# A change to a kernel

A Trainium2 kernel in Tile. Each change is traced through the code before it is run; then its result is given, and at the end why.

## The inputs

From the reference program:

~~~python
D_MODEL = 1024
BATCH = 1
SEQ = 512
DEPTH = 1
D_MIX = D_MODEL
D_ATTN = D_MIX // 2
D_LRU = D_MIX - D_ATTN
HEAD_DIM = 64
N_ATTN_HEADS = D_ATTN // HEAD_DIM
N_LRU_BLOCKS = 8
LRU_BLOCK = D_LRU // N_LRU_BLOCKS
CONV_WIDTH = 4
RG_C = 8.0
MOBA_BLOCK = 256
MOBA_TOPK = 3
Q_CHUNK = 32
D_IN = 4 * D_ATTN + 2 * D_LRU
EPS = 1e-6
kernel_name = "hybrid_moba_rglru_adaln"
_drawn_inputs = setup_inputs
def setup_inputs(seed: int = 0) -> dict:
    key = jax.random.key(seed)
    ks = jax.random.split(key, 20)
    f32 = jnp.float32
    L = DEPTH
    nrm = lambda k, shape, s: jax.random.normal(k, shape, f32) * s
    u = jax.random.uniform(ks[13], (L, D_LRU), f32, 0.9, 0.999)
    a0 = u ** (1.0 / RG_C)
    return {
        "x": jax.random.normal(ks[0], (BATCH, SEQ, D_MODEL), f32),
        "c": jax.random.normal(ks[1], (BATCH, D_MODEL), f32),
        "norm_w": 1.0 + nrm(ks[2], (L, D_MODEL), 0.05),
        "ada_w": nrm(ks[3], (L, D_MODEL, 3 * D_MODEL), D_MODEL ** -0.5),
        "ada_b": nrm(ks[4], (L, 3 * D_MODEL), 0.01),
        "w_in": nrm(ks[5], (L, D_MODEL, D_IN), D_MODEL ** -0.5),
        "conv_w": nrm(ks[6], (L, CONV_WIDTH, D_LRU), CONV_WIDTH ** -0.5),
        "conv_b": nrm(ks[7], (L, D_LRU), 0.01),
        "rg_a_w": nrm(ks[8], (L, N_LRU_BLOCKS, LRU_BLOCK, LRU_BLOCK), LRU_BLOCK ** -0.5),
        "rg_a_b": nrm(ks[9], (L, D_LRU), 0.01),
        "rg_x_w": nrm(ks[10], (L, N_LRU_BLOCKS, LRU_BLOCK, LRU_BLOCK), LRU_BLOCK ** -0.5),
        "rg_x_b": nrm(ks[11], (L, D_LRU), 0.01),
        "rg_lambda": jnp.log(a0) - jnp.log1p(-a0),
        "attn_out_norm_w": 1.0 + nrm(ks[14], (L, D_ATTN), 0.05),
        "lru_out_norm_w": 1.0 + nrm(ks[15], (L, D_LRU), 0.05),
        "w_out": nrm(ks[16], (L, D_MIX, D_MODEL), D_MIX ** -0.5),
        "final_norm_w": 1.0 + nrm(ks[17], (D_MODEL,), 0.05),
    }
def setup_inputs(seed=0):
    import zlib
    import numpy as np
    out = dict(_drawn_inputs(seed))
    spreads = {}
    factors = {'ada_b': 4.631,
     'conv_b': 8.0,
     'rg_a_b': 59.939,
     'rg_x_b': 23.333,
     'attn_out_norm_w': 3.379,
     'lru_out_norm_w': 3.894}
    for name, (base, spread) in spreads.items():
        noise = np.random.default_rng([zlib.crc32(name.encode()), seed]).standard_normal(out[name].shape)
        drawn = base * np.exp(spread * noise) if base else spread * noise
        out[name] = __import__('jax').numpy.asarray(drawn.astype(out[name].dtype))
    for name, factor in factors.items():
        out[name] = (out[name] * factor).astype(out[name].dtype)
    return out
~~~

## The kernel

This version passes the check below.

~~~python
from contextlib import ExitStack
import numpy as np
import concourse.bass as bass
import concourse.tile as tile
from concourse import mybir
from concourse._compat import with_exitstack
from concourse.masks import make_identity
F32 = mybir.dt.float32
F32R = mybir.dt.float32r
AF = mybir.ActivationFunctionType
OP = mybir.AluOpType
AX = mybir.AxisListType
P = 128
S = 512
D = 1024
KT = D // P
NT = S // P
HD = 64
EPS = 1e-6
NEG = -3e38
FIRST = [8, 9, 10, 11, 0, 4, 16]
REST = [17, 18, 19, 1, 5, 12, 20, 21, 13, 22, 23, 2, 6, 14, 3, 7, 15]
_V = [("c", 8), ("nw", 8), ("bsh", 8), ("bsc", 8), ("cw", 16), ("cb", 4), ("ba", 4), ("bx", 4),
      ("lam", 4), ("wa", 4), ("wl", 4)]
VOFF, NV = {}, 0
for _n, _w in _V:
    VOFF[_n] = (NV, NV + _w)
    NV += _w
@with_exitstack
def hybrid_kernel(ctx, tc, x, vecs, ada_ss, ada_g, bgate, w1, wt, gw, w_out, fnw, out):
    nc = tc.nc
    V, A, G, T = nc.vector, nc.scalar, nc.gpsimd, nc.tensor
    nosync = mybir.DependencyInfo(mybir.DependencyClass.NoSync, mybir.DependencyReason.DATA)
    cp = ctx.enter_context(tc.tile_pool(name="cp", bufs=1))
    sb = ctx.enter_context(tc.tile_pool(name="sb", bufs=2))
    pp = ctx.enter_context(tc.tile_pool(name="pp", bufs=2, space=bass.MemoryType.PSUM))
    ph = ctx.enter_context(ExitStack())
    late = {"pool": ph.enter_context(tc.tile_pool(name="first", bufs=2))}
    LATE = ("ada", "p0", "p1", "p2", "p3", "zs", "t0h", "t0l", "t1h", "t1l", "t2h", "t2l", "t3")
    BUFS = {"raw": 3, "wh": 3, "wl": 3, "ada": 7, "h": 8, "qk": 6, "zs": 2, "p0": 2, "p1": 2, "p2": 2, "p3": 2, "p8": 5, "junk": 1, "tmp": 4,
            "t0h": 2, "t0l": 2, "t1h": 2, "t1l": 2, "t2h": 2, "t2l": 2, "t3": 2}
    cnt = [0]
    def st(shape, tag, dt=F32):
        cnt[0] += 1
        return (late["pool"] if tag in LATE else sb).tile(shape, dt, tag=tag, bufs=BUFS[tag], name=f"{tag}_{cnt[0]}")
    def ps(tag, shape=(P, S)):
        cnt[0] += 1
        return pp.tile(list(shape), F32, tag=tag, bufs=2, name=f"ps_{tag}_{cnt[0]}")
    def const(shape, name, dt=F32):
        return cp.tile(shape, dt, tag=name, name=name)
    runs = {"set": None, "now": [], "before": []}
    def act(o, i, f, group=None, **kw):
        ins = A.activation(o, i, f, **kw)
        if group is not None:
            if runs["set"] != group:
                if runs["now"]:
                    runs["before"] = runs["now"]
                runs["set"], runs["now"] = group, []
            for b in runs["before"]:
                tc.add_manual_dep(ins.ins, b.ins.name, nosync, reason="activation table")
            runs["now"].append(ins)
        return ins
    def f32(ap):
        return ap.bitcast(F32)
    def sub_lo(eng, o, full, hi):
        eng.tensor_tensor(o, full, f32(hi), op=OP.subtract)
    vec = const([P, NV], "vec")
    nc.sync.dma_start(vec, vecs)
    def vc(name, i=None, n=1):
        a, b = VOFF[name]
        return vec[:, a:b] if i is None else vec[:, a + i:a + i + n]
    ident = const([P, P], "ident")
    make_identity(nc, ident)
    ones = const([P, P], "ones")
    G.memset(ones, 1.0)
    eps = const([P, 1], "eps")
    G.memset(eps, EPS)
    mhalf = const([P, NT], "mhalf")
    G.memset(mhalf, -0.5)
    DW = 512
    dist = const([P, DW], "dist")
    G.iota(dist, pattern=[[8, DW]], base=-8 * 384, channel_multiplier=-8, allow_small_or_imprecise_dtypes=True)
    G.affine_select(dist, dist, pattern=[[-1, DW]], base=384, channel_multiplier=1,
                    compare_op=OP.is_ge, fill=NEG)
    sc = const([P, KT], "sc")
    act(sc, vc("c"), AF.Sigmoid, "sigmoid")
    V.tensor_tensor(sc, sc, vc("c"), op=OP.mult)
    mb = const([P, KT, 2], "mb")
    V.tensor_copy(mb[:, :, 0], vc("bsh"))
    V.scalar_tensor_tensor(mb[:, :, 1], vc("bsc"), 1.0, vc("nw"), op0=OP.add, op1=OP.mult)
    whalf = const([P, 2, 4], "whalf")
    V.tensor_scalar(whalf[:, 0], vc("wa"), 0.5, None, op0=OP.mult)
    V.tensor_scalar(whalf[:, 1], vc("wl"), 0.5, None, op0=OP.mult)
    ada_t = {}
    def load_ada(j):
        ada_t[j] = []
        for h in range(2):
            t = st([P, 4, 2 * P], "ada")
            nc.sync.dma_start(t, ada_ss[j, h])
            ada_t[j].append(t)
    w1raw = {}
    def load_w1(k):
        w1raw[k] = st([P, 7 * P], "raw")
        nc.sync.dma_start(w1raw[k], w1[k])
    xs = []
    for t in range(NT):
        xt = st([P, D], "qk")
        nc.sync.dma_start(xt, x[t * P:(t + 1) * P])
        xs.append(xt)
    load_ada(0)
    load_w1(0)
    load_ada(1)
    load_w1(1)
    load_ada(2)
    load_w1(2)
    xT = [st([P, 4, S], "p8") for _ in range(2)]
    ss = const([P, NT], "ss")
    act(ss[:, 0:1], eps, AF.Sqrt, "sqrt")
    warm = ps("pt", (P, NT, P))
    for i in range(32):
        T.transpose(warm[:, i % NT], ident, ident)
    for t in range(NT):
        junk = st([P, D], "wl")
        act(junk, xs[t], AF.Square, accum_out=ss[:, t:t + 1])
        act(ss[:, t:t + 1], ss[:, t:t + 1], AF.Sqrt, "sqrt", scale=1.0 / D, bias=eps)
        V.reciprocal(ss[:, t:t + 1], ss[:, t:t + 1])
        V.tensor_scalar(xs[t], xs[t], ss[:, t:t + 1], None, op0=OP.mult)
        for h in range(2):
            b = ps(("acc", "pv", "s", "pt")[t], (P, 4, P))
            for i in range(4):
                T.transpose(b[:, i], xs[t][:, (4 * h + i) * P:(4 * h + i + 1) * P], ident)
            dst = xT[h][:, :, t * P:(t + 1) * P]
            if h == 0:
                act(dst, b, AF.Copy)
            else:
                V.tensor_copy(dst, b)
    hh, hl = {}, {}
    hiT = [st([P, 2, S], "h", F32R) for _ in range(4)]
    loT = [st([P, 2, S], "h", F32R) for _ in range(4)]
    AB = const([P, KT, 2], "AB")
    pv4 = [ps("acc"), ps("acc"), ps("pv"), ps("pv")]
    pq0, pk0, pxl0 = ps("s"), ps("s"), ps("pt")
    def modulate(j):
        acc = st([P, 2, 2 * P], "tmp")
        for k in range(KT):
            src = ada_t[j][k // 4][:, k % 4]
            o = acc[:, k % 2]
            if k < 2:
                V.tensor_scalar(o, src, sc[:, k:k + 1], None, op0=OP.mult)
            else:
                V.scalar_tensor_tensor(o, src, sc[:, k:k + 1], o, op0=OP.mult, op1=OP.add)
        pa = ps("pt", (P, 2, 2, P))
        for i in range(2):
            for k in range(2):
                T.transpose(pa[:, i, k], acc[:, k, i * P:(i + 1) * P], ident)
        mod = AB[:, j]
        junk = st([P, 2, P], "junk")
        act(junk, pa[:, 0], AF.Copy, accum_out=mod[:, 0:1])
        act(junk, pa[:, 1], AF.Identity, scale=vc("nw", j), accum_out=mod[:, 1:2])
        V.tensor_tensor(mod, mod, mb[:, j], op=OP.add)
        hf = st([P, S], "tmp")
        act(hf, xT[j // 4][:, j % 4], AF.Identity, scale=mod[:, 1:2], bias=mod[:, 0:1])
        hh[j], hl[j] = hiT[j // 2][:, j % 2], loT[j // 2][:, j % 2]
        act(hh[j], hf, AF.Copy)
        sub_lo(V, hl[j], hf, hh[j])
    def first(j):
        wh = st([P, 7 * P], "wh", F32R)
        wl = st([P, 7 * P], "wl", F32R)
        act(wh, w1raw[j], AF.Copy)
        sub_lo(G, wl, w1raw[j], wh)
        for a_, b_ in ((hh, wh), (hl, wh), (hh, wl)):
            s0 = j == 0 and b_ is wh and a_ is hh
            s1_ = j == KT - 1 and b_ is wl
            for n, pt_ in enumerate((pq0, pk0, pxl0)):
                T.matmul(pt_, b_[:, (4 + n) * P:(5 + n) * P], a_[j], start=s0, stop=s1_)
            for t in range(NT):
                T.matmul(pv4[t], a_[j][:, t * P:(t + 1) * P], b_[:, :4 * P], start=s0, stop=s1_)
    modulate(0)
    for j in range(KT):
        if 2 <= j < KT - 1:
            load_ada(j + 1)
            load_w1(j + 1)
        if j + 1 < KT:
            modulate(j + 1)
        first(j)
    lam = vc("lam")
    sp = const([P, 8, 4], "sp")
    ab, m, e, d2, s1, s2, pol, csp = (sp[:, i] for i in range(8))
    V.scalar_tensor_tensor(ab, lam, -1.0, lam, op0=OP.mult, op1=OP.max)
    tc.keep_in_program_order(act(e, ab, AF.Exp, "exp", scale=-1.0))
    V.tensor_scalar(m, lam, -1.0, 0.0, op0=OP.mult, op1=OP.max)
    V.tensor_scalar(d2, e, 2.0, None, op0=OP.add)
    V.reciprocal(d2, d2)
    V.tensor_tensor(s1, e, d2, op=OP.mult)
    V.tensor_tensor(s2, s1, s1, op=OP.mult)
    V.tensor_scalar(pol, s2, 2.0 / 15, 2.0 / 13, op0=OP.mult, op1=OP.add)
    for n in (11, 9, 7, 5, 3, 1):
        V.tensor_tensor(pol, pol, s2, op=OP.mult)
        V.tensor_scalar(pol, pol, 2.0 / n, None, op0=OP.add)
    V.tensor_tensor(pol, pol, s1, op=OP.mult)
    V.tensor_tensor(csp, m, pol, op=OP.add)
    V.tensor_scalar(csp, csp, 8.0, None, op0=OP.mult)
    nsp = const([P, 2, 4], "nsp")
    V.tensor_scalar(nsp[:, 0], csp, -1.0, None, op0=OP.mult)
    V.tensor_scalar(nsp[:, 1], csp, -2.0, None, op0=OP.mult)
    ph.close()
    late["pool"] = ctx.enter_context(tc.tile_pool(name="later", bufs=2))
    chunks = {}
    def load_chunk(i):
        r = st([P, KT, P], "raw")
        nc.sync.dma_start(r, wt[i])
        h_ = st([P, KT, P], "wh", F32R)
        l_ = st([P, KT, P], "wl", F32R)
        act(h_, r, AF.Copy)
        sub_lo(V if i % 2 else G, l_, r, h_)
        chunks[i] = (h_, l_)
    nxt = [0]
    def ahead(i):
        while nxt[0] < len(REST) and nxt[0] <= i:
            load_chunk(nxt[0])
            nxt[0] += 1
    def project(n, tag="acc"):
        i = REST.index(n)
        ahead(i + 2)
        h_, l_ = chunks.pop(i)
        o = ps(tag)
        for k in range(KT):
            T.matmul(o, h_[:, k], hh[k], start=k == 0, stop=False)
            T.matmul(o, h_[:, k], hl[k], start=False, stop=False)
            T.matmul(o, l_[:, k], hh[k], start=False, stop=k == KT - 1)
        return o
    vh = [const([P, S], f"vh{t}", F32R) for t in range(3)]
    vl = [const([P, S], f"vl{t}", F32R) for t in range(3)]
    v3 = const([P, S], "v3")
    lsum = const([P, 8, NT], "lsum")
    mneg = const([P, 8, NT], "mneg")
    def evac_v():
        for t in range(3):
            act(vh[t], pv4[t], AF.Copy)
            sub_lo(V, vl[t], pv4[t], vh[t])
        act(v3, pv4[3], AF.Copy)
    def evac_qk(p, pq, pk):
        q = st([P, 2, S], "qk", F32R)
        k1 = st([P, 2, S], "qk", F32R)
        k2 = st([P, 2, S], "qk", F32R)
        r = (slice(0, HD), slice(HD, P))
        for i in range(2):
            sl = 2.0 ** (2 * p + i + 1)
            act(q[r[i], i], pq[r[i]], AF.Copy, scale=sl)
            V.scalar_tensor_tensor(q[r[1 - i], i], pq[r[i]], sl, f32(q[r[i], i]), op0=OP.mult, op1=OP.subtract)
        for i in range(2):
            act(k1[r[i], i], pk[r[i]], AF.Copy)
            V.tensor_tensor(k1[r[1 - i], i], pk[r[i]], f32(k1[r[i], i]), op=OP.subtract)
        for i in range(2):
            act(k2[r[1 - i], i], pk[r[i]], AF.Copy)
            V.tensor_tensor(k2[r[i], i], pk[r[i]], f32(k1[r[i], i]), op=OP.subtract)
        return q, k1, k2
    def head_scores(hd, qk):
        p, i = divmod(hd, 2)
        q, k1, k2 = qk
        slope = 2.0 ** -(hd + 1)
        res = []
        for t in range(NT):
            w = (t + 1) * P
            wm = max(w, 2 * P)
            b = ps("s")
            T.matmul(b[:, :wm], q[:, i, t * P:(t + 1) * P], k1[:, i, :wm], start=True, stop=False)
            T.matmul(b[:, :wm], q[:, i, t * P:(t + 1) * P], k2[:, i, :wm], start=False, stop=True)
            pr = st([P, w], f"p{t}")
            V.tensor_tensor_reduce(pr[:, :w], b[:, :w], dist[:, 384 - t * P:384 - t * P + w], scale=-slope / 8,
                                   scalar=3.4e38, op0=OP.add, op1=OP.min, accum_out=mneg[:, hd, t:t + 1])
            act(pr[:, :w], pr[:, :w], AF.Exp, "exp", scale=-1.0, bias=mneg[:, hd, t:t + 1],
                accum_out=lsum[:, hd, t:t + 1])
            V.reciprocal(lsum[:, hd, t:t + 1], lsum[:, hd, t:t + 1])
            G.tensor_scalar(pr[:, :w], pr[:, :w], lsum[:, hd, t:t + 1], 1.0, op0=OP.mult, op1=OP.mult)
            res.append(pr)
        return res
    def head_out(hd, pr):
        p = hd // 2
        pt = []
        for kt in range(NT):
            w = S - kt * P
            b = ps("pt")
            for t in range(kt, NT):
                T.transpose(b[:, (t - kt) * P:(t - kt + 1) * P], pr[t][:, kt * P:(kt + 1) * P], ident)
            if kt < 3:
                h_ = st([P, w], f"t{kt}h", F32R)
                l_ = st([P, w], f"t{kt}l", F32R)
                act(h_, b[:, :w], AF.Copy)
                sub_lo(V, l_, b[:, :w], h_)
                pt.append((h_, l_))
            else:
                f_ = st([P, w], "t3")
                V.tensor_copy(f_, b[:, :w])
                pt.append(f_)
        o = ps("pv")
        vs = slice(p * P, (p + 1) * P)
        for kt in range(3):
            h_, l_ = pt[kt]
            T.matmul(o[:, kt * P:], vh[kt][:, vs], h_, start=kt == 0, stop=False)
            T.matmul(o[:, kt * P:], vh[kt][:, vs], l_, start=False, stop=False)
            T.matmul(o[:, kt * P:], vl[kt][:, vs], h_, start=False, stop=False)
        T.matmul(o[:, 3 * P:], v3[:, vs], pt[3], start=False, stop=True)
        return o
    def gate_z(o, pz):
        t = st([P, S], "tmp")
        act(t, pz, AF.Tanh, "exp", scale=0.5)
        V.scalar_tensor_tensor(o, t, 1.0, pz, op0=OP.add, op1=OP.mult)
    def lru_in(i, pxl, xc):
        act(xc[:, i], pxl, AF.Identity, scale=vc("cw", 12 + i), bias=vc("cb", i))
        for d in range(1, 4):
            V.scalar_tensor_tensor(xc[:, i, d:], pxl[:, :S - d], vc("cw", (3 - d) * 4 + i), xc[:, i, d:],
                                   op0=OP.mult, op1=OP.add)
    def lru_gates(i, xc, r, g):
        xh = st([P, S], "tmp", F32R)
        xl = st([P, S], "tmp", F32R)
        act(xh, xc[:, i], AF.Copy)
        sub_lo(V, xl, xc[:, i], xh)
        for n, (o, bias) in enumerate(((r, "ba"), (g, "bx"))):
            b = ps("acc")
            T.matmul(b, wbh[:, 4 * n + i], xh, start=True, stop=False)
            T.matmul(b, wbh[:, 4 * n + i], xl, start=False, stop=False)
            T.matmul(b, wbl[:, 4 * n + i], xh, start=False, stop=True)
            act(o[:, i], b, AF.Sigmoid, "sigmoid", bias=vc(bias, i))
    wbd = st([P, 8, P], "raw")
    G.memset(wbd, 0.0)
    for g in range(2):
        for h in range(2):
            nc.sync.dma_start(wbd[h * HD:(h + 1) * HD, 4 * g:4 * g + 4, h * HD:(h + 1) * HD], gw[g, h])
    wbh = st([P, 8, P], "wh", F32R)
    wbl = st([P, 8, P], "wl", F32R)
    ahead(1)
    evac_v()
    qk0 = evac_qk(0, pq0, pk0)
    xc = st([P, 4, S], "p8")
    r_ = st([P, 4, S], "p8")
    g_ = st([P, 4, S], "p8")
    lru_in(0, pxl0, xc)
    act(wbh, wbd, AF.Copy)
    sub_lo(G, wbl, wbd, wbh)
    lru_gates(0, xc, r_, g_)
    for i in range(1, 4):
        lru_in(i, project(16 + i), xc)
        lru_gates(i, xc, r_, g_)
    th = st([P, 4, S], "p8")
    a_ = st([P, 4, S], "p8")
    for i in range(4):
        act(th[:, i], r_[:, i], AF.Tanh, "sigmoid", scale=csp[:, i:i + 1])
    for i in range(4):
        act(a_[:, i], r_[:, i], AF.Exp, "exp", scale=nsp[:, 0, i:i + 1])
        act(r_[:, i], r_[:, i], AF.Exp, "exp", scale=nsp[:, 1, i:i + 1])
        V.scalar_tensor_tensor(th[:, i], r_[:, i], 1.0, th[:, i], op0=OP.add, op1=OP.mult)
        G.tensor_tensor(g_[:, i], g_[:, i], xc[:, i], op=OP.mult)
    for i in range(4):
        act(th[:, i], th[:, i], AF.Sqrt, "sqrt")
        G.tensor_tensor(g_[:, i], g_[:, i], th[:, i], op=OP.mult)
        V.tensor_tensor_scan(g_[:, i], a_[:, i], g_[:, i], initial=0.0, op0=OP.mult, op1=OP.add)
    yl = g_
    pr0 = [head_scores(i, qk0) for i in range(2)]
    gi = const([P, D], "gi")
    G.memset(gi, 0.0)
    nc.sync.dma_start(gi[0:1], bgate)
    for k in range(KT):
        t = st([P, D], "raw")
        nc.sync.dma_start(t, ada_g[k * P:(k + 1) * P])
        V.scalar_tensor_tensor(gi, t, sc[:, k:k + 1], gi, op0=OP.mult, op1=OP.add)
    def attend(hd, pr, zs, yzf, sq):
        p, i = divmod(hd, 2)
        r = slice(i * HD, (i + 1) * HD)
        o = head_out(hd, pr)
        V.scalar_tensor_tensor(yzf[r], zs[r], whalf[r, 0, p:p + 1], o[r], op0=OP.mult, op1=OP.mult)
        act(sq[r], o[r], AF.Square)
    stat = const([P, 2, S], "stat")
    yz = {}
    def pair(p, qk, pr, filler):
        zs = st([P, S], "zs")
        gate_z(zs, project(12 + p))
        if pr is None:
            pr = [head_scores(2 * p + i, qk) for i in range(2)]
        filler()
        yzf = st([P, S], "tmp")
        sq = stat[:, 0] if p == 0 else st([P, S], "tmp")
        for i in range(2):
            attend(2 * p + i, pr[i], zs, yzf, sq)
        act(yz["ah"][:, p], yzf, AF.Copy)
        sub_lo(V, yz["al"][:, p], yzf, yz["ah"][:, p])
        if p:
            G.tensor_tensor(stat[:, 0], stat[:, 0], sq, op=OP.add)
    def lru_out(i):
        zs = st([P, S], "tmp")
        gate_z(zs, project(20 + i))
        sq = stat[:, 1] if i == 0 else st([P, S], "tmp")
        act(sq, yl[:, i], AF.Square)
        if i:
            G.tensor_tensor(stat[:, 1], stat[:, 1], sq, op=OP.add)
        V.scalar_tensor_tensor(zs, zs, whalf[:, 1, i:i + 1], yl[:, i], op0=OP.mult, op1=OP.mult)
        act(yz["lh"][:, i], zs, AF.Copy)
        sub_lo(V, yz["ll"][:, i], zs, yz["lh"][:, i])
    rs = const([P, 2, NT], "rs")
    def row_stat(i):
        b = ps("pt", (P, NT, P))
        for t in range(NT):
            T.transpose(b[:, t], stat[:, i, t * P:(t + 1) * P], ident)
        V.tensor_reduce(rs[:, i], b, axis=AX.X, op=OP.add)
        V.tensor_scalar(rs[:, i], rs[:, i], 1.0 / S, EPS, op0=OP.mult, op1=OP.add)
        G.tensor_tensor(rs[:, i], rs[:, i], mhalf, op=OP.pow)
    yz["lh"] = st([P, 4, S], "p8", F32R)
    yz["ll"] = st([P, 4, S], "p8", F32R)
    qk = {}
    def next_qk(p):
        pq = project(p)
        pk = project(4 + p)
        qk[p] = evac_qk(p, pq, pk)
    next_qk(1)
    yz["ah"] = st([P, 4, S], "p8", F32R)
    yz["al"] = st([P, 4, S], "p8", F32R)
    pair(0, qk0, pr0, lambda: None)
    lru_out(0)
    lru_out(1)
    def f1():
        lru_out(2)
        lru_out(3)
        next_qk(2)
    pair(1, qk[1], None, f1)
    pair(2, qk[2], None, lambda: next_qk(3))
    gb = const([P, D], "gb")
    def gate_bcast():
        for n in range(2):
            b = ps("acc")
            T.matmul(b, ones, gi[:, n * S:(n + 1) * S], start=True, stop=True)
            V.tensor_copy(gb[:, n * S:(n + 1) * S], b)
    gate_bcast()
    woh, wol = {}, {}
    where = {4: ("ada", "ada"), 5: ("wh", "wl"), 6: ("wh", "wl"), 7: ("wh", "wl"),
             0: ("h", "h"), 1: ("h", "h"), 2: ("h", "h"), 3: ("h", "h")}
    def load_wo(c):
        r = st([P, D], "raw")
        nc.sync.dma_start(r, w_out[c * P:(c + 1) * P])
        G.tensor_tensor(r, r, gb, op=OP.mult)
        if c == 4:
            w2 = st([P, 2, D], "p8", F32R)
            woh[c], wol[c] = w2[:, 0], w2[:, 1]
        else:
            woh[c] = st([P, D], where[c][0], F32R)
            wol[c] = st([P, D], where[c][1], F32R)
        act(woh[c], r, AF.Copy)
        sub_lo(V, wol[c], r, woh[c])
    xo = []
    def fl():
        for c in (4, 5, 6, 7):
            load_wo(c)
    pair(3, qk[3], None, lambda: None)
    fl()
    row_stat(1)
    for c in range(4):
        load_wo(c)
    fw = st([P, D], "raw")
    nc.sync.dma_start(fw, fnw.to_broadcast([P, D]))
    for t in range(NT):
        xt = st([P, D], "qk")
        nc.sync.dma_start(xt, x[t * P:(t + 1) * P])
        xo.append(xt)
    row_stat(0)
    def outproj(b, yh, yl_, c0, t, n):
        ts_, ns = slice(t * P, (t + 1) * P), slice(n * S, (n + 1) * S)
        for i in range(4):
            c = c0 + i
            T.matmul(b, yh[:, i, ts_], woh[c][:, ns], start=i == 0, stop=False)
            T.matmul(b, yl_[:, i, ts_], woh[c][:, ns], start=False, stop=False)
            T.matmul(b, yh[:, i, ts_], wol[c][:, ns], start=False, stop=i == 3)
    fs = const([P, NT, 2], "fs")
    for t in range(NT):
        for n in range(2):
            ns = slice(n * S, (n + 1) * S)
            b = ps("acc")
            outproj(b, yz["lh"], yz["ll"], 4, t, n)
            V.scalar_tensor_tensor(xo[t][:, ns], b, rs[:, 1, t:t + 1], xo[t][:, ns], op0=OP.mult, op1=OP.add)
    for t in range(NT):
        for n in range(2):
            ns = slice(n * S, (n + 1) * S)
            b = ps("s" if n else "pv")
            outproj(b, yz["ah"], yz["al"], 0, t, n)
            V.scalar_tensor_tensor(xo[t][:, ns], b, rs[:, 0, t:t + 1], xo[t][:, ns], op0=OP.mult, op1=OP.add)
            junk = st([P, S], "tmp")
            act(junk, xo[t][:, ns], AF.Square, accum_out=fs[:, t, n:n + 1])
        f = fs[:, t, 0:1]
        V.tensor_tensor(f, f, fs[:, t, 1:2], op=OP.add)
        act(f, f, AF.Sqrt, "sqrt", scale=1.0 / D, bias=eps)
        V.reciprocal(f, f)
        for n in range(2):
            ns = slice(n * S, (n + 1) * S)
            V.scalar_tensor_tensor(xo[t][:, ns], xo[t][:, ns], f, fw[:, ns], op0=OP.mult, op1=OP.mult)
            nc.sync.dma_start(out[t * P:(t + 1) * P, ns], xo[t][:, ns])
TC = {"schedule_with_timeline_sim": True}
def _layout(i):
    g = {k: np.asarray(v) for k, v in i.items()}
    def cols(a):
        return a.reshape(-1, P).T
    ada = g["ada_w"][0]
    w = g["w_in"][0].reshape(KT, P, 24, P)
    parts = {
        "c": cols(g["c"][0]), "nw": cols(g["norm_w"][0]), "bsh": cols(g["ada_b"][0, :D]),
        "bsc": cols(g["ada_b"][0, D:2 * D]), "cw": cols(g["conv_w"][0]), "cb": cols(g["conv_b"][0]),
        "ba": cols(g["rg_a_b"][0]), "bx": cols(g["rg_x_b"][0]), "lam": cols(g["rg_lambda"][0]),
        "wa": cols(g["attn_out_norm_w"][0]), "wl": cols(g["lru_out_norm_w"][0]),
    }
    gates = np.stack([g["rg_a_w"][0], g["rg_x_w"][0]]).reshape(2, 4, 2, HD, HD)
    a = {
        "x": g["x"][0],
        "vecs": np.concatenate([parts[n] for n, _ in _V], axis=1),
        "ada_ss": ada[:, :2 * D].reshape(2, 4, P, 2, KT, P).transpose(4, 0, 2, 1, 3, 5).reshape(KT, 2, P, 4, 2 * P),
        "ada_g": ada[:, 2 * D:],
        "bgate": g["ada_b"][:, 2 * D:],
        "w1": w[:, :, FIRST].reshape(KT, P, len(FIRST) * P),
        "wt": w[:, :, REST].transpose(2, 1, 0, 3),
        "gw": gates.transpose(0, 2, 3, 1, 4),
        "w_out": g["w_out"][0],
        "fnw": g["final_norm_w"].reshape(1, D),
    }
    return {k: np.ascontiguousarray(v) for k, v in a.items()}
def kernel(**inputs):
    import concourse.bacc as _bacc
    from concourse.bass_utils import run_bass_kernel_spmd as _run
    nc = _bacc.Bacc("TRN2", target_bir_lowering=False, num_devices=1)
    arrays, args = {}, []
    for name, a in _layout(inputs).items():
        arrays[f"in_{name}"] = a
        args.append(nc.dram_tensor(f"in_{name}", a.shape, mybir.dt.from_np(a.dtype), kind="ExternalInput").ap())
    o = nc.dram_tensor("out_y", (S, D), F32, kind="ExternalOutput").ap()
    with tile.TileContext(nc, **TC) as tc:
        hybrid_kernel(tc, *args, o)
    r = _run(nc, [arrays], core_ids=[0])
    return r.results[0]["out_y"].reshape(1, S, D)
~~~

## The check

Each version is built for the chip and then run in the instruction-level simulator with its race detector on. The run must end, and the outputs must be finite and agree with the reference within bounds. A version can fail by a data race, a semaphore race, a deadlock, NaN or inf, wrong values, a read of memory that it has not written, or a refusal by the build. The simulator fills memory that was never written with NaN and refuses most reads of bytes that still belong to an earlier tile. Tile gives a tile its slot at its first write; tiles of one tag take their slots in the order in which the code first writes them, while other ready work may be reordered; a deadlock over slots is found when the kernel is built.

## Change 1, to the kernel above

~~~diff
--- before.py
+++ after.py
@@ -16,10 +16,14 @@
 KT = D // P
 NT = S // P
 HD = 64
+MANUAL = {mybir.EngineType.PE}
 EPS = 1e-6
 NEG = -3e38
 FIRST = [8, 9, 10, 11, 0, 4, 16]
-REST = [17, 18, 19, 1, 5, 12, 20, 21, 13, 22, 23, 2, 6, 14, 3, 7, 15]
+REST = [1, 5, 12, 17, 18, 13, 19, 2, 6, 20, 21, 14, 3, 7, 22, 23, 15]
+FS, FT = 1, 1
+FA = [7, 5, 5, 6, 6, 6, 4, 4]
+FC = [6, 6, 6, 6, 6, 6, 4, 0]
 _V = [("c", 8), ("nw", 8), ("bsh", 8), ("bsc", 8), ("cw", 16), ("cb", 4), ("ba", 4), ("bx", 4),
       ("lam", 4), ("wa", 4), ("wl", 4)]
 VOFF, NV = {}, 0
@@ -36,8 +40,8 @@
     pp = ctx.enter_context(tc.tile_pool(name="pp", bufs=2, space=bass.MemoryType.PSUM))
     ph = ctx.enter_context(ExitStack())
     late = {"pool": ph.enter_context(tc.tile_pool(name="first", bufs=2))}
-    LATE = ("ada", "p0", "p1", "p2", "p3", "zs", "t0h", "t0l", "t1h", "t1l", "t2h", "t2l", "t3")
-    BUFS = {"raw": 3, "wh": 3, "wl": 3, "ada": 7, "h": 8, "qk": 6, "zs": 2, "p0": 2, "p1": 2, "p2": 2, "p3": 2, "p8": 5, "junk": 1, "tmp": 4,
+    LATE = ("ada", "junk", "ag", "part", "p0", "p1", "p2", "p3", "zs", "t0h", "t0l", "t1h", "t1l", "t2h", "t2l", "t3")
+    BUFS = {"raw": 3, "wh": 3, "wl": 3, "ada": 7, "h": 8, "qk": 6, "zs": 2, "p0": 2, "p1": 2, "p2": 2, "p3": 2, "p8": 5, "ag": 2, "junk": 1, "tmp": 4, "part": 2,
             "t0h": 2, "t0l": 2, "t1h": 2, "t1l": 2, "t2h": 2, "t2l": 2, "t3": 2}
     cnt = [0]
     def st(shape, tag, dt=F32):
@@ -64,6 +68,7 @@
         return ap.bitcast(F32)
     def sub_lo(eng, o, full, hi):
         eng.tensor_tensor(o, full, f32(hi), op=OP.subtract)
+    ctx.enter_context(tc.manual_schedule(engines=MANUAL))
     vec = const([P, NV], "vec")
     nc.sync.dma_start(vec, vecs)
     def vc(name, i=None, n=1):
@@ -140,7 +145,7 @@
     AB = const([P, KT, 2], "AB")
     pv4 = [ps("acc"), ps("acc"), ps("pv"), ps("pv")]
     pq0, pk0, pxl0 = ps("s"), ps("s"), ps("pt")
-    def modulate(j):
+    def chain(j):
         acc = st([P, 2, 2 * P], "tmp")
         for k in range(KT):
             src = ada_t[j][k // 4][:, k % 4]
@@ -149,6 +154,8 @@
                 V.tensor_scalar(o, src, sc[:, k:k + 1], None, op0=OP.mult)
             else:
                 V.scalar_tensor_tensor(o, src, sc[:, k:k + 1], o, op0=OP.mult, op1=OP.add)
+        return acc
+    def modulate(j, acc):
         pa = ps("pt", (P, 2, 2, P))
         for i in range(2):
             for k in range(2):
@@ -175,14 +182,21 @@
                 T.matmul(pt_, b_[:, (4 + n) * P:(5 + n) * P], a_[j], start=s0, stop=s1_)
             for t in range(NT):
                 T.matmul(pv4[t], a_[j][:, t * P:(t + 1) * P], b_[:, :4 * P], start=s0, stop=s1_)
-    modulate(0)
+            yield
+    acc = chain(0)
+    modulate(0, acc)
     for j in range(KT):
         if 2 <= j < KT - 1:
             load_ada(j + 1)
             load_w1(j + 1)
         if j + 1 < KT:
-            modulate(j + 1)
-        first(j)
+            acc = chain(j + 1)
+        steps = first(j)
+        next(steps)
+        next(steps)
+        if j + 1 < KT:
+            modulate(j + 1, acc)
+        next(steps)
     lam = vc("lam")
     sp = const([P, 8, 4], "sp")
     ab, m, e, d2, s1, s2, pol, csp = (sp[:, i] for i in range(8))
@@ -219,16 +233,32 @@
         while nxt[0] < len(REST) and nxt[0] <= i:
             load_chunk(nxt[0])
             nxt[0] += 1
-    def project(n, tag="acc"):
-        i = REST.index(n)
-        ahead(i + 2)
-        h_, l_ = chunks.pop(i)
-        o = ps(tag)
-        for k in range(KT):
-            T.matmul(o, h_[:, k], hh[k], start=k == 0, stop=False)
-            T.matmul(o, h_[:, k], hl[k], start=False, stop=False)
-            T.matmul(o, l_[:, k], hh[k], start=False, stop=k == KT - 1)
-        return o
+    queue = []
+    def fill(n):
+        while n > 0 and queue:
+            name, gen = queue[0]
+            try:
+                next(gen)
+                n -= 1
+            except StopIteration:
+                queue.pop(0)
+    def need(name):
+        while any(q[0] == name for q in queue):
+            fill(1)
+    def project(n, done, tag="acc"):
+        def gen():
+            i = REST.index(n)
+            ahead(i + 2)
+            h_, l_ = chunks.pop(i)
+            o = ps(tag)
+            for k in range(KT):
+                T.matmul(o, h_[:, k], hh[k], start=k == 0, stop=False)
+                T.matmul(o, h_[:, k], hl[k], start=False, stop=False)
+                T.matmul(o, l_[:, k], hh[k], start=False, stop=k == KT - 1)
+                if k == KT - 1:
+                    done(o)
+                yield
+        queue.append((n, gen()))
     vh = [const([P, S], f"vh{t}", F32R) for t in range(3)]
     vl = [const([P, S], f"vl{t}", F32R) for t in range(3)]
     v3 = const([P, S], "v3")
@@ -239,27 +269,31 @@
             act(vh[t], pv4[t], AF.Copy)
             sub_lo(V, vl[t], pv4[t], vh[t])
         act(v3, pv4[3], AF.Copy)
-    def evac_qk(p, pq, pk):
+    qk = {}
+    half = (slice(0, HD), slice(HD, P))
+    def evac_q(p, pq):
         q = st([P, 2, S], "qk", F32R)
+        for i, r in enumerate(half):
+            sl = 2.0 ** (2 * p + i + 1)
+            act(q[r, i], pq[r], AF.Copy, scale=sl)
+            V.scalar_tensor_tensor(q[half[1 - i], i], pq[r], sl, f32(q[r, i]), op0=OP.mult, op1=OP.subtract)
+        qk[p] = [q]
+    def evac_k(p, pk):
         k1 = st([P, 2, S], "qk", F32R)
         k2 = st([P, 2, S], "qk", F32R)
-        r = (slice(0, HD), slice(HD, P))
-        for i in range(2):
-            sl = 2.0 ** (2 * p + i + 1)
-            act(q[r[i], i], pq[r[i]], AF.Copy, scale=sl)
-            V.scalar_tensor_tensor(q[r[1 - i], i], pq[r[i]], sl, f32(q[r[i], i]), op0=OP.mult, op1=OP.subtract)
-        for i in range(2):
-            act(k1[r[i], i], pk[r[i]], AF.Copy)
-            V.tensor_tensor(k1[r[1 - i], i], pk[r[i]], f32(k1[r[i], i]), op=OP.subtract)
-        for i in range(2):
-            act(k2[r[1 - i], i], pk[r[i]], AF.Copy)
-            V.tensor_tensor(k2[r[i], i], pk[r[i]], f32(k1[r[i], i]), op=OP.subtract)
-        return q, k1, k2
-    def head_scores(hd, qk):
+        for i, r in enumerate(half):
+            act(k1[r, i], pk[r], AF.Copy)
+            V.tensor_tensor(k1[half[1 - i], i], pk[r], f32(k1[r, i]), op=OP.subtract)
+        for i, r in enumerate(half):
+            act(k2[half[1 - i], i], pk[r], AF.Copy)
+            V.tensor_tensor(k2[r, i], pk[r], f32(k1[r, i]), op=OP.subtract)
+        qk[p] += [k1, k2]
+    prob = {}
+    def scores(hd):
         p, i = divmod(hd, 2)
-        q, k1, k2 = qk
+        q, k1, k2 = qk[p]
         slope = 2.0 ** -(hd + 1)
-        res = []
+        prob[hd] = []
         for t in range(NT):
             w = (t + 1) * P
             wm = max(w, 2 * P)
@@ -267,135 +301,141 @@
             T.matmul(b[:, :wm], q[:, i, t * P:(t + 1) * P], k1[:, i, :wm], start=True, stop=False)
             T.matmul(b[:, :wm], q[:, i, t * P:(t + 1) * P], k2[:, i, :wm], start=False, stop=True)
             pr = st([P, w], f"p{t}")
-            V.tensor_tensor_reduce(pr[:, :w], b[:, :w], dist[:, 384 - t * P:384 - t * P + w], scale=-slope / 8,
-                                   scalar=3.4e38, op0=OP.add, op1=OP.min, accum_out=mneg[:, hd, t:t + 1])
-            act(pr[:, :w], pr[:, :w], AF.Exp, "exp", scale=-1.0, bias=mneg[:, hd, t:t + 1],
-                accum_out=lsum[:, hd, t:t + 1])
-            V.reciprocal(lsum[:, hd, t:t + 1], lsum[:, hd, t:t + 1])
-            G.tensor_scalar(pr[:, :w], pr[:, :w], lsum[:, hd, t:t + 1], 1.0, op0=OP.mult, op1=OP.mult)
-            res.append(pr)
-        return res
-    def head_out(hd, pr):
+            mn, ls = mneg[:, hd, t:t + 1], lsum[:, hd, t:t + 1]
+            V.tensor_tensor_reduce(pr, b[:, :w], dist[:, 384 - t * P:384 - t * P + w], scale=-slope / 8,
+                                   scalar=3.4e38, op0=OP.add, op1=OP.min, accum_out=mn)
+            act(pr, pr, AF.Exp, "exp", scale=-1.0, bias=mn, accum_out=ls)
+            V.reciprocal(ls, ls)
+            G.tensor_scalar(pr, pr, ls, 1.0, op0=OP.mult, op1=OP.mult)
+            prob[hd].append(pr)
+            fill(FS)
+    def attend(hd):
         p = hd // 2
+        pr = prob.pop(hd)
         pt = []
+        b = None
         for kt in range(NT):
             w = S - kt * P
-            b = ps("pt")
+            if kt < 3:
+                b = ps("pt")
+                c0 = 0
+            else:
+                c0 = 2 * P
             for t in range(kt, NT):
-                T.transpose(b[:, (t - kt) * P:(t - kt + 1) * P], pr[t][:, kt * P:(kt + 1) * P], ident)
+                T.transpose(b[:, c0 + (t - kt) * P:c0 + (t - kt + 1) * P], pr[t][:, kt * P:(kt + 1) * P], ident)
+            bb = b[:, c0:c0 + w]
             if kt < 3:
                 h_ = st([P, w], f"t{kt}h", F32R)
                 l_ = st([P, w], f"t{kt}l", F32R)
-                act(h_, b[:, :w], AF.Copy)
-                sub_lo(V, l_, b[:, :w], h_)
+                act(h_, bb, AF.Copy)
+                sub_lo(V, l_, bb, h_)
                 pt.append((h_, l_))
             else:
                 f_ = st([P, w], "t3")
-                V.tensor_copy(f_, b[:, :w])
+                V.tensor_copy(f_, bb)
                 pt.append(f_)
+            if kt != 2:
+                fill(FT)
         o = ps("pv")
         vs = slice(p * P, (p + 1) * P)
         for kt in range(3):
             h_, l_ = pt[kt]
             T.matmul(o[:, kt * P:], vh[kt][:, vs], h_, start=kt == 0, stop=False)
+            T.matmul(o[:, kt * P:], vl[kt][:, vs], h_, start=False, stop=False)
             T.matmul(o[:, kt * P:], vh[kt][:, vs], l_, start=False, stop=False)
-            T.matmul(o[:, kt * P:], vl[kt][:, vs], h_, start=False, stop=False)
         T.matmul(o[:, 3 * P:], v3[:, vs], pt[3], start=False, stop=True)
         return o
     def gate_z(o, pz):
         t = st([P, S], "tmp")
         act(t, pz, AF.Tanh, "exp", scale=0.5)
         V.scalar_tensor_tensor(o, t, 1.0, pz, op0=OP.add, op1=OP.mult)
-    def lru_in(i, pxl, xc):
+    def lru_in(i, pxl):
         act(xc[:, i], pxl, AF.Identity, scale=vc("cw", 12 + i), bias=vc("cb", i))
         for d in range(1, 4):
             V.scalar_tensor_tensor(xc[:, i, d:], pxl[:, :S - d], vc("cw", (3 - d) * 4 + i), xc[:, i, d:],
                                    op0=OP.mult, op1=OP.add)
-    def lru_gates(i, xc, r, g):
-        xh = st([P, S], "tmp", F32R)
-        xl = st([P, S], "tmp", F32R)
-        act(xh, xc[:, i], AF.Copy)
-        sub_lo(V, xl, xc[:, i], xh)
-        for n, (o, bias) in enumerate(((r, "ba"), (g, "bx"))):
-            b = ps("acc")
-            T.matmul(b, wbh[:, 4 * n + i], xh, start=True, stop=False)
-            T.matmul(b, wbh[:, 4 * n + i], xl, start=False, stop=False)
-            T.matmul(b, wbl[:, 4 * n + i], xh, start=False, stop=True)
-            act(o[:, i], b, AF.Sigmoid, "sigmoid", bias=vc(bias, i))
-    wbd = st([P, 8, P], "raw")
-    G.memset(wbd, 0.0)
-    for g in range(2):
-        for h in range(2):
-            nc.sync.dma_start(wbd[h * HD:(h + 1) * HD, 4 * g:4 * g + 4, h * HD:(h + 1) * HD], gw[g, h])
-    wbh = st([P, 8, P], "wh", F32R)
-    wbl = st([P, 8, P], "wl", F32R)
-    ahead(1)
-    evac_v()
-    qk0 = evac_qk(0, pq0, pk0)
-    xc = st([P, 4, S], "p8")
-    r_ = st([P, 4, S], "p8")
-    g_ = st([P, 4, S], "p8")
-    lru_in(0, pxl0, xc)
-    act(wbh, wbd, AF.Copy)
-    sub_lo(G, wbl, wbd, wbh)
-    lru_gates(0, xc, r_, g_)
-    for i in range(1, 4):
-        lru_in(i, project(16 + i), xc)
-        lru_gates(i, xc, r_, g_)
-    th = st([P, 4, S], "p8")
-    a_ = st([P, 4, S], "p8")
-    for i in range(4):
-        act(th[:, i], r_[:, i], AF.Tanh, "sigmoid", scale=csp[:, i:i + 1])
-    for i in range(4):
-        act(a_[:, i], r_[:, i], AF.Exp, "exp", scale=nsp[:, 0, i:i + 1])
-        act(r_[:, i], r_[:, i], AF.Exp, "exp", scale=nsp[:, 1, i:i + 1])
-        V.scalar_tensor_tensor(th[:, i], r_[:, i], 1.0, th[:, i], op0=OP.add, op1=OP.mult)
-        G.tensor_tensor(g_[:, i], g_[:, i], xc[:, i], op=OP.mult)
-    for i in range(4):
-        act(th[:, i], th[:, i], AF.Sqrt, "sqrt")
-        G.tensor_tensor(g_[:, i], g_[:, i], th[:, i], op=OP.mult)
-        V.tensor_tensor_scan(g_[:, i], a_[:, i], g_[:, i], initial=0.0, op0=OP.mult, op1=OP.add)
-    yl = g_
-    pr0 = [head_scores(i, qk0) for i in range(2)]
-    gi = const([P, D], "gi")
-    G.memset(gi, 0.0)
-    nc.sync.dma_start(gi[0:1], bgate)
-    for k in range(KT):
-        t = st([P, D], "raw")
-        nc.sync.dma_start(t, ada_g[k * P:(k + 1) * P])
-        V.scalar_tensor_tensor(gi, t, sc[:, k:k + 1], gi, op0=OP.mult, op1=OP.add)
-    def attend(hd, pr, zs, yzf, sq):
+    def lru_gates():
+        wbd = st([P, 8, P], "raw")
+        G.memset(wbd, 0.0)
+        for g in range(2):
+            for h in range(2):
+                nc.sync.dma_start(wbd[half[h], 4 * g:4 * g + 4, half[h]], gw[g, h])
+        wbh = st([P, 8, P], "qk", F32R)
+        wbl = st([P, 8, P], "qk", F32R)
+        act(wbh, wbd, AF.Copy)
+        sub_lo(G, wbl, wbd, wbh)
+        for i in range(4):
+            xh = st([P, S], "tmp", F32R)
+            xl = st([P, S], "tmp", F32R)
+            act(xh, xc[:, i], AF.Copy)
+            sub_lo(V, xl, xc[:, i], xh)
+            for n, (o, bias) in enumerate(((lr, "ba"), (lg, "bx"))):
+                b = ps("pv")
+                T.matmul(b, wbh[:, 4 * n + i], xh, start=True, stop=False)
+                T.matmul(b, wbl[:, 4 * n + i], xh, start=False, stop=False)
+                T.matmul(b, wbh[:, 4 * n + i], xl, start=False, stop=True)
+                act(o[:, i], b, AF.Sigmoid, "sigmoid", bias=vc(bias, i))
+        for i in range(4):
+            G.tensor_tensor(lg[:, i], lg[:, i], xc[:, i], op=OP.mult)
+        la = st([P, 4, S], "p8")
+        for i in range(4):
+            th = st([P, S], "tmp")
+            act(th, lr[:, i], AF.Tanh, "exp", scale=csp[:, i:i + 1])
+            act(la[:, i], lr[:, i], AF.Exp, "exp", scale=nsp[:, 0, i:i + 1])
+            act(lr[:, i], lr[:, i], AF.Exp, "exp", scale=nsp[:, 1, i:i + 1])
+            V.scalar_tensor_tensor(lr[:, i], lr[:, i], 1.0, th, op0=OP.add, op1=OP.mult)
+        return la
+    def lru_scan(la):
+        for i in range(4):
+            act(lr[:, i], lr[:, i], AF.Sqrt, "sqrt")
+            G.tensor_tensor(lg[:, i], lg[:, i], lr[:, i], op=OP.mult)
+            V.tensor_tensor_scan(lg[:, i], la[:, i], lg[:, i], initial=0.0, op0=OP.mult, op1=OP.add)
+    def gate_chain():
+        G.memset(gb, 0.0)
+        nc.sync.dma_start(gb[0:1], bgate)
+        for k in range(KT):
+            for n in range(2):
+                ns = slice(n * S, (n + 1) * S)
+                t = st([P, S], "ag")
+                nc.sync.dma_start(t, ada_g[k * P:(k + 1) * P, ns])
+                V.scalar_tensor_tensor(gb[:, ns], t, sc[:, k:k + 1], gb[:, ns], op0=OP.mult, op1=OP.add)
+    def gate_bcast():
+        for n in range(2):
+            b = ps("pv")
+            T.matmul(b, ones, gb[:, n * S:(n + 1) * S], start=True, stop=True)
+            V.tensor_copy(gb[:, n * S:(n + 1) * S], b)
+    stat = const([P, 2, S], "stat")
+    zs = {}
+    yz = {}
+    part = {}
+    def z_attn(p, pz):
+        zs[p] = st([P, S], "zs")
+        gate_z(zs[p], pz)
+    def head(hd):
         p, i = divmod(hd, 2)
-        r = slice(i * HD, (i + 1) * HD)
-        o = head_out(hd, pr)
-        V.scalar_tensor_tensor(yzf[r], zs[r], whalf[r, 0, p:p + 1], o[r], op0=OP.mult, op1=OP.mult)
+        need(12 + p)
+        o = attend(hd)
+        if i == 0:
+            part[p] = (st([P, S], "part"), stat[:, 0] if p == 0 else st([P, S], "part"))
+        yzf, sq = part[p]
+        r = half[i]
+        V.scalar_tensor_tensor(yzf[r], zs[p][r], whalf[r, 0, p:p + 1], o[r], op0=OP.mult, op1=OP.mult)
         act(sq[r], o[r], AF.Square)
-    stat = const([P, 2, S], "stat")
-    yz = {}
-    def pair(p, qk, pr, filler):
-        zs = st([P, S], "zs")
-        gate_z(zs, project(12 + p))
-        if pr is None:
-            pr = [head_scores(2 * p + i, qk) for i in range(2)]
-        filler()
-        yzf = st([P, S], "tmp")
-        sq = stat[:, 0] if p == 0 else st([P, S], "tmp")
-        for i in range(2):
-            attend(2 * p + i, pr[i], zs, yzf, sq)
-        act(yz["ah"][:, p], yzf, AF.Copy)
-        sub_lo(V, yz["al"][:, p], yzf, yz["ah"][:, p])
-        if p:
-            G.tensor_tensor(stat[:, 0], stat[:, 0], sq, op=OP.add)
-    def lru_out(i):
-        zs = st([P, S], "tmp")
-        gate_z(zs, project(20 + i))
+        if i == 1:
+            act(yz["ah"][:, p], yzf, AF.Copy)
+            sub_lo(V, yz["al"][:, p], yzf, yz["ah"][:, p])
+            if p:
+                G.tensor_tensor(stat[:, 0], stat[:, 0], sq, op=OP.add)
+    def lru_out(i, pz):
+        z = st([P, S], "tmp")
+        gate_z(z, pz)
         sq = stat[:, 1] if i == 0 else st([P, S], "tmp")
-        act(sq, yl[:, i], AF.Square)
+        act(sq, lg[:, i], AF.Square)
         if i:
             G.tensor_tensor(stat[:, 1], stat[:, 1], sq, op=OP.add)
-        V.scalar_tensor_tensor(zs, zs, whalf[:, 1, i:i + 1], yl[:, i], op0=OP.mult, op1=OP.mult)
-        act(yz["lh"][:, i], zs, AF.Copy)
-        sub_lo(V, yz["ll"][:, i], zs, yz["lh"][:, i])
+        V.scalar_tensor_tensor(z, z, whalf[:, 1, i:i + 1], lg[:, i], op0=OP.mult, op1=OP.mult)
+        act(yz["lh"][:, i], z, AF.Copy)
+        sub_lo(V, yz["ll"][:, i], z, yz["lh"][:, i])
     rs = const([P, 2, NT], "rs")
     def row_stat(i):
         b = ps("pt", (P, NT, P))
@@ -404,35 +444,7 @@
         V.tensor_reduce(rs[:, i], b, axis=AX.X, op=OP.add)
         V.tensor_scalar(rs[:, i], rs[:, i], 1.0 / S, EPS, op0=OP.mult, op1=OP.add)
         G.tensor_tensor(rs[:, i], rs[:, i], mhalf, op=OP.pow)
-    yz["lh"] = st([P, 4, S], "p8", F32R)
-    yz["ll"] = st([P, 4, S], "p8", F32R)
-    qk = {}
-    def next_qk(p):
-        pq = project(p)
-        pk = project(4 + p)
-        qk[p] = evac_qk(p, pq, pk)
-    next_qk(1)
-    yz["ah"] = st([P, 4, S], "p8", F32R)
-    yz["al"] = st([P, 4, S], "p8", F32R)
-    pair(0, qk0, pr0, lambda: None)
-    lru_out(0)
-    lru_out(1)
-    def f1():
-        lru_out(2)
-        lru_out(3)
-        next_qk(2)
-    pair(1, qk[1], None, f1)
-    pair(2, qk[2], None, lambda: next_qk(3))
-    gb = const([P, D], "gb")
-    def gate_bcast():
-        for n in range(2):
-            b = ps("acc")
-            T.matmul(b, ones, gi[:, n * S:(n + 1) * S], start=True, stop=True)
-            V.tensor_copy(gb[:, n * S:(n + 1) * S], b)
-    gate_bcast()
     woh, wol = {}, {}
-    where = {4: ("ada", "ada"), 5: ("wh", "wl"), 6: ("wh", "wl"), 7: ("wh", "wl"),
-             0: ("h", "h"), 1: ("h", "h"), 2: ("h", "h"), 3: ("h", "h")}
     def load_wo(c):
         r = st([P, D], "raw")
         nc.sync.dma_start(r, w_out[c * P:(c + 1) * P])
@@ -441,45 +453,108 @@
             w2 = st([P, 2, D], "p8", F32R)
             woh[c], wol[c] = w2[:, 0], w2[:, 1]
         else:
-            woh[c] = st([P, D], where[c][0], F32R)
-            wol[c] = st([P, D], where[c][1], F32R)
+            woh[c] = st([P, D], "wh" if c > 4 else "h", F32R)
+            wol[c] = st([P, D], "wl" if c > 4 else "h", F32R)
         act(woh[c], r, AF.Copy)
         sub_lo(V, wol[c], r, woh[c])
     xo = []
-    def fl():
-        for c in (4, 5, 6, 7):
-            load_wo(c)
-    pair(3, qk[3], None, lambda: None)
-    fl()
-    row_stat(1)
-    for c in range(4):
-        load_wo(c)
-    fw = st([P, D], "raw")
-    nc.sync.dma_start(fw, fnw.to_broadcast([P, D]))
-    for t in range(NT):
-        xt = st([P, D], "qk")
-        nc.sync.dma_start(xt, x[t * P:(t + 1) * P])
-        xo.append(xt)
-    row_stat(0)
-    def outproj(b, yh, yl_, c0, t, n):
+    def out_steps(b, yh, yl_, c0, t, n):
         ts_, ns = slice(t * P, (t + 1) * P), slice(n * S, (n + 1) * S)
         for i in range(4):
             c = c0 + i
             T.matmul(b, yh[:, i, ts_], woh[c][:, ns], start=i == 0, stop=False)
             T.matmul(b, yl_[:, i, ts_], woh[c][:, ns], start=False, stop=False)
             T.matmul(b, yh[:, i, ts_], wol[c][:, ns], start=False, stop=i == 3)
+            yield
+    def out_lru(t, n):
+        def gen():
+            ns = slice(n * S, (n + 1) * S)
+            b = ps("acc")
+            for i, _ in enumerate(out_steps(b, yz["lh"], yz["ll"], 4, t, n)):
+                if i == 3:
+                    V.scalar_tensor_tensor(xo[t][:, ns], b, rs[:, 1, t:t + 1], xo[t][:, ns], op0=OP.mult, op1=OP.add)
+                yield
+        queue.append((("o", t, n), gen()))
+    gb = const([P, D], "gb")
+    xc = st([P, 4, S], "p8")
+    evac_q(0, pq0)
+    evac_k(0, pk0)
+    ahead(1)
+    project(1, lambda o: evac_q(1, o), "pt")
+    project(5, lambda o: evac_k(1, o))
+    project(12, lambda o: z_attn(0, o))
+    for i in (1, 2):
+        project(16 + i, lambda o, i=i: lru_in(i, o))
+    project(13, lambda o: z_attn(1, o))
+    project(19, lambda o: lru_in(3, o))
+    project(2, lambda o: evac_q(2, o))
+    project(6, lambda o: evac_k(2, o))
+    for i in (0, 1):
+        project(20 + i, lambda o, i=i: lru_out(i, o))
+    project(14, lambda o: z_attn(2, o))
+    project(3, lambda o: evac_q(3, o))
+    project(7, lambda o: evac_k(3, o))
+    for i in (2, 3):
+        project(20 + i, lambda o, i=i: lru_out(i, o))
+    project(15, lambda o: z_attn(3, o))
+    evac_v()
+    lru_in(0, pxl0)
+    fill(6)
+    scores(0)
+    la = None
+    for hd in range(8):
+        if hd < 7:
+            q = (hd + 1) // 2
+            if q:
+                need(q)
+                need(4 + q)
+            scores(hd + 1)
+        if hd == 0:
+            gate_chain()
+        if hd == 1:
+            yz["ah"] = st([P, 4, S], "p8", F32R)
+            yz["al"] = st([P, 4, S], "p8", F32R)
+        if hd == 2:
+            need(19)
+            gate_bcast()
+            lr = st([P, 4, S], "p8")
+            lg = st([P, 4, S], "p8")
+            la = lru_gates()
+        if hd == 3:
+            lru_scan(la)
+            yz["lh"] = st([P, 4, S], "p8", F32R)
+            yz["ll"] = st([P, 4, S], "p8", F32R)
+        if hd == 5:
+            need(15)
+            for c in (4, 5, 6, 7):
+                load_wo(c)
+            for t in range(NT):
+                xt = st([P, D], "qk")
+                nc.sync.dma_start(xt, x[t * P:(t + 1) * P])
+                xo.append(xt)
+            row_stat(1)
+            for c in range(4):
+                load_wo(c)
+            for t in range(NT):
+                for n in range(2):
+                    out_lru(t, n)
+        fill(FA[hd])
+        head(hd)
+        fill(FC[hd])
+    fw = st([P, D], "raw")
+    nc.sync.dma_start(fw, fnw.to_broadcast([P, D]))
+    fill(1000)
     fs = const([P, NT, 2], "fs")
+    first_out = True
     for t in range(NT):
         for n in range(2):
             ns = slice(n * S, (n + 1) * S)
-            b = ps("acc")
-            outproj(b, yz["lh"], yz["ll"], 4, t, n)
-            V.scalar_tensor_tensor(xo[t][:, ns], b, rs[:, 1, t:t + 1], xo[t][:, ns], op0=OP.mult, op1=OP.add)
-    for t in range(NT):
-        for n in range(2):
-            ns = slice(n * S, (n + 1) * S)
-            b = ps("s" if n else "pv")
-            outproj(b, yz["ah"], yz["al"], 0, t, n)
+            b = ps(("s", "pv")[n])
+            for _ in out_steps(b, yz["ah"], yz["al"], 0, t, n):
+                pass
+            if first_out:
+                row_stat(0)
+                first_out = False
             V.scalar_tensor_tensor(xo[t][:, ns], b, rs[:, 0, t:t + 1], xo[t][:, ns], op0=OP.mult, op1=OP.add)
             junk = st([P, S], "tmp")
             act(junk, xo[t][:, ns], AF.Square, accum_out=fs[:, t, n:n + 1])
~~~

### Trace

1. The hunks in order.
- Constants: `MANUAL`, a new `REST` order, and fill counts `FS`, `FT`, `FA`, `FC`.
- Pools: `junk` moves to the phase pool; `ag` and `part` are added, two slots each.
- `tc.manual_schedule(engines=MANUAL)`: PE keeps the written order.
- `modulate` splits into `chain` (DVE) and `modulate`; `first` becomes a three-step generator.
- `project` becomes a queued generator of 8 steps, with `fill` and `need`; its PSUM tag is `acc`, or `pt` for chunk 1.
- `evac_qk` splits into `evac_q` and `evac_k`; `scores` fills one step per tile.
- `attend`: the kt=3 transpose shares kt=2's `pt` bank at columns 256:384.
- LRU: `wbh`/`wbl` move to tag `qk`, gate matmuls to `pv`; `th` becomes `tmp` tiles; `lr` is updated in place.
- Gate: `gi` is gone; `gb` accumulates and is overwritten in place.
- Tail: `out_lru` is queued; `row_stat(0)` follows the first attention output product.

2. `first`/`modulate`. The `yield` stands inside the loop over the three operand pairs, so two `next` calls emit hh·wh and hl·wh, and the third emits hh·wl. `start` is true only at j=0 in pass one, `stop` only at j=7 in pass three. `pxl0` holds one `pt` slot, and each `pa` uses the other, read out before the next `pa`. `pa(0)` is written before `pxl0`; slots come at first write. At j=2, `load_ada(3)` needs two of 7 `ada` slots with three pairs loaded; pair 0 is already consumed. This closes.

3. Queue count. The order is 1,5,12,17,18,13,19,2,6,20,21,14,3,7,22,23,15, equal to `REST`, so `chunks.pop(i)` finds its entry. Completion steps: 1 at 8, 5 at 16, 12 at 24, 17 at 32, 18 at 40, 13 at 48, 19 at 56, 2 at 64, 6 at 72, 20 at 80, 21 at 88, 14 at 96, 3 at 104, 7 at 112, 22 at 120, 23 at 128, 15 at 136.
Progress: `fill(6)` gives 6; `scores(0)` 10; `scores(1)` 14; `fill(7)` 21; `need(12)` 25, since popping an exhausted entry takes one step of the next; `attend(0)` 28; `fill(6)` 34. hd=1: 38, 43, 46, 52. hd=2: `scores(3)` 56, `need(19)` 57, then 62, 65, 71. hd=3: `need(6)` 73, `scores(4)` 77, then `lru_scan`.

4. Can `lru_out(0)` read `lg` before the scan, or `yz["lh"]` before it exists? Its `done` runs at step 80. The count at the scan is 77, and `yz["lh"]` is set next. Chunk 20 ends in the following `fill(6)`, reaching 83. The margin is three steps, and the count is fixed by Python. No.

5. The remainder: hd=3 ends at 92, hd=4 at 111. hd=5: `need(7)` 113, `scores(6)` 117, `need(15)` drains to 136. Then 32 out steps: 6, 9, 15 at hd=5; 19, 23, 26, 30 at hd=6; 32 at hd=7. No `done` function calls `fill`, so no generator is re-entered.

6. Tag `pt` under fixed PE order. Chunk 1 holds a `pt` slot from step 1 to 8; the other slot's `pxl0` is read by `lru_in(0, pxl0)`, written before `fill(6)`. The first `attend` begins at step 25, so no open projection holds `pt`. Later projections use `acc` one at a time. `s` and `pv` tiles always have their readers written before the next reuse. No PE wait points forward here.

7. Shared bank in `attend`. Could the kt=3 transpose collide with ACT or DVE reading kt=2's columns? A PSUM collision is possible per bank and quadrant, as the Trainium skill's PSUM page states, even at disjoint columns. But both use one tile `b`, and Tile serialises same-bank accesses of two engines within a tensor, so PE waits for `act(h_, bb)` and `sub_lo`. Those need `t2h`/`t2l`, two slots each, freed by earlier heads. Transposes overwrite whole elements, and no group accumulates in that bank, so cleared bits harm nothing.

8. Tag `p8`, 5 slots, in write order: xT0, xT1, xc, ah, al, lr, lg, la, lh, ll, w2. `lr` and `lg` take the xT slots. `la` needs xc gone; its last read, `G.tensor_tensor(lg[:, i], lg[:, i], xc[:, i], ...)`, is written before. Would lh need ah's slot by rotation? Slots come from a free pool: lr and la are free after the scan. w2 takes lg's slot, dead after `lru_out(3)` at step 128.

9. Tag `qk`, 6 slots. Pairs 0 and 1 fill six; `wbh`, `wbl` and q2 reuse pair 0's after `scores(1)`; k1 and k2 of pair 2 reuse pair 1's after `scores(3)`. Pair 3 follows. At hd=5 pair 3 holds three slots until `scores(7)`, and four `xt` are asked for. Does `xt[3]`, whose slot is released only by later code, close a cycle? `scores(7)` comes at out step 19; the work before it touches `xo[0]`, `xo[1]` and `woh[4..7]`, whose loads precede the `xt` loads. `out_lru(3, 0)` starts at out step 25. Weights 0..3 behind `xt[3]` serve only the last products. Only PE is pinned, so DVE may take the ready `scores(7)` reductions ahead of `wol[0..3]`. No cycle.

10. Other tags. `p0..p3`: `scores(hd+1)` needs head hd-1 finished; `attend(hd-1)` precedes it. `zs`: z 2 at step 96 needs zs 0, dead after head(1); z 3 needs zs 1, dead after head(3). `part`: each pair ends before the next starts. `wh`/`wl`: chunk i+2 loads as chunk i begins, three in all. `h`: all eight tiles are dead after chunk 15, before `load_wo(0)`.

11. Space, bytes per partition. `cp`: 26,656 rounding small tiles to 32 bytes (v tiles 14,336; `stat` and `gb` 8,192; `dist` 2,048; ident and ones 1,024; the rest 1,056). `sb`: raw, wh, wl 36,864; h 32,768; qk 24,576; p8 40,960; tmp 8,192; sum 143,360. `later`: p 10,240; zs 4,096; t 19,456; ag 4,096; part 4,096; sum 41,984. Total 212,000, against about 208 KiB usable (the skill's SBUF page). It fits by about 800.

12. Values. (1+exp(-2x))·tanh(x) is 1-exp(-2x), as before; `th` and `la` read `lr` before its in-place Exp. `Tanh` is in the exp set by the Trainium skill's ScalarE page, so the group label is sound. `gb` is zeroed, row 0 gets the bias, and the ones matmul sums partitions; the copy back waits for the matmul reading that half. `sq` halves are both written before the full add. `row_stat(0)` precedes the first read of `rs[:, 0]`.

13. Operands: Pool reads no PSUM in the new lines (`lg`, `xc`, `lr`, `wbd` are SBUF). `manual_schedule` has no printed definition; nothing shown contradicts its use.

14. Weighing: no forward wait blocks PE, every early read has its writer, and space closes narrowly. The riskiest access is the fourth `xt` in `qk`, closed by `scores(hd + 1)` at hd=6 preceding `out_lru(3, 0)`. The forecast is a pass; what remains in doubt is the small space margin and that late slot.

Verdict before the run: it passes the check (chance of passing: 78 in 100).

### Result

The version passed the check.

## Why change 1 passed

A near version deadlocked:

~~~text
DeadlockException: Deadlock detected!
Tile tmp_244_1302 (needed by I-1304, InstActivation from kernel.py::57) is waiting for a slot of tag 'tmp' of pool 'sb' (bufs=4); all of that tag's slots are held by tmp_236_1274, tmp_237_1275, tmp_240_1288, tmp_241_1289.
Tile wh_234_1270 (needed by I-1272, InstActivation from kernel.py::57) is waiting for a slot of tag 'wh' of pool 'sb' (bufs=3); all of that tag's slots are held by wh_197_1104, wh_214_1181, wh_226_1248.
Tile raw_293_1549 (needed by I-1550, InstDMACopy from kernel.py::225) is waiting for a slot of tag 'raw' of pool 'sb' (bufs=3); all of that tag's slots are held by raw_233_1264, raw_268_1408, raw_277_1464.
[cut]
~~~

From that version to this one:

~~~diff
--- before.py
+++ after.py
@@ -361,6 +361,6 @@
             for h in range(2):
                 nc.sync.dma_start(wbd[half[h], 4 * g:4 * g + 4, half[h]], gw[g, h])
-        wbh = st([P, 8, P], "wh", F32R)
-        wbl = st([P, 8, P], "wl", F32R)
+        wbh = st([P, 8, P], "qk", F32R)
+        wbl = st([P, 8, P], "qk", F32R)
         act(wbh, wbd, AF.Copy)
         sub_lo(G, wbl, wbd, wbh)
~~~

The tightest place is `lru_gates()` at `hd == 2`. `need(19)` stops at step 57: project 19's generator ended at 56, and popping it runs the first step of project 2. That step called `ahead(i + 2)` with i = 7, so chunks 7, 8 and 9 hold all three `wh` and all three `wl` slots, chunk 7 with seven k-steps still unwritten.

Here `wbh = st([P, 8, P], "qk", F32R)` and `wbl` draw instead on pair 0's `qk` tiles, whose last readers, `scores(1)`, were written at hd=0. Pair 0's three slots are free: `wbh`, `wbl`, then q2 at step 64.

In the near version `wbh` asked for a fourth `wh` slot. The gate matmuls are written before project 2's remaining matmuls, and `MANUAL` pins PE to written order (likely; the builder's code is not printed). So `wbh` waits on matmuls queued behind its own readers.

By creation count, `wh_234` is likely `wbh`, `raw_233` `wbd`, `tmp_236`/`237` and `tmp_240`/`241` the first two `xh`/`xl` pairs, `tmp_244` the third `xh`; the `tmp` and `raw` lines follow from the cycle. The rule, a slot at first write within a tag's written order, comes from the check's text; the full tags come from the message.

The trace in hindsight. The forecast was right. Steps 9 and 10 decide it together: step 9 gives `wbh` and `wbl` pair 0's dead `qk` slots, and step 10 counts "three in all" for `wh`/`wl`, which leaves no room there. Neither step states that link, and step 14 ranked the fourth `xt` as riskiest, whereas the near version broke at `wbh`. Recounted: steps 57, 77, 136 and out step 19 hold, as do the 212,000 bytes. The result settles the builder-side doubts: the space margin of about 800 bytes, the late `xt` slot and the unprinted `manual_schedule`, on which steps 6 and 9 rested. It says nothing of a chip.

To carry over. When one engine is pinned to written order and work is split into resumable steps, count the slots held by half-emitted generators at each point where a new tile of that tag is first written, and check that their releasing reads are written before the new tile's readers on that engine.
